# A change to a kernel

A Trainium2 kernel in raw Bass. Each change is traced through the code before it is run; then its result is given, and at the end why.

## The inputs

From the reference program:

~~~python
D_MODEL = 1024
BATCH = 1
SEQ = 256
DEPTH = 2
N_A_LAYERS = DEPTH // 2
N_B_LAYERS = DEPTH - N_A_LAYERS
D_FF = ((8 * D_MODEL // 3) + 127) // 128 * 128
CONV_WIDTH = 31
HEAD_DIM = 128
N_HEADS = D_MODEL // HEAD_DIM
MOBA_BLOCK = 256
MOBA_TOPK = 3
Q_CHUNK = 32
RMS_EPS = 1e-6
LN_EPS = 1e-5
MACARON_WEIGHT = 0.5
NEG_INF = -1e30
GRID_W = 64
NORM_EPS = 1e-6
NA_HEADS = 8
NA_HEAD_DIM = 64
NA_WIDTH = NA_HEADS * NA_HEAD_DIM
NA_KH_MAX = 8
NA_KW = 16
SSD_D_INNER = D_MODEL
SSD_HEAD_DIM = 64
SSD_HEADS = SSD_D_INNER // SSD_HEAD_DIM
SSD_GROUPS = 4
SSD_STATE = 128
SSD_CONV = 4
SSD_CHUNK = 128
SSD_CONV_DIM = SSD_D_INNER + 2 * SSD_GROUPS * SSD_STATE
DT_MIN = 0.001
DT_MAX = 0.1
EVEN_SPLITS = [NA_WIDTH, 2 * NA_WIDTH, 3 * NA_WIDTH,
               3 * NA_WIDTH + SSD_D_INNER,
               3 * NA_WIDTH + SSD_D_INNER + SSD_CONV_DIM]
EVEN_IN_WIDTH = 3 * NA_WIDTH + SSD_D_INNER + SSD_CONV_DIM + 2 * SSD_HEADS
EVEN_MIX_WIDTH = NA_WIDTH + SSD_D_INNER
def setup_inputs(seed=0):
    out = dict(first_inputs(seed))
    for name, value in second_inputs(seed + 1).items():
        if name != "x":
            out[name + "_2"] = value
    return out
def setup_inputs(seed=0):
    import zlib
    import numpy as np
    out = dict(_drawn_inputs(seed))
    spreads = {}
    factors = {'ffn_norm_post': 3.133,
     'kv_norm': 3.862,
     'even_mix_norm_2': 4.556,
     'na_q_norm_2': 8.0,
     'na_k_norm_2': 8.0,
     'na_rel_bias_2': 8.0,
     'ssd_conv_b_2': 8.0,
     'ssd_D_2': 200.0,
     'ssd_out_norm_2': 6.736,
     'odd_mix_norm_2': 8.0,
     'gqa_q_norm_2': 8.0,
     'gqa_k_norm_2': 8.0,
     'ffn_norm_2': 5.234}
    for name, (base, spread) in spreads.items():
        noise = np.random.default_rng([zlib.crc32(name.encode()), seed]).standard_normal(out[name].shape)
        drawn = base * np.exp(spread * noise) if base else spread * noise
        out[name] = __import__('jax').numpy.asarray(drawn.astype(out[name].dtype))
    for name, factor in factors.items():
        out[name] = (out[name] * factor).astype(out[name].dtype)
    return out
~~~

## The kernel

This version passes the check below. Parts that the changes do not touch are left out, as marked.

~~~python
from contextlib import ExitStack
import numpy as np
import concourse.bass as bass
from concourse import mybir
F32 = mybir.dt.float32
F32R = mybir.dt.float32r
ACT = mybir.ActivationFunctionType
ALU = mybir.AluOpType
AX = mybir.AxisListType
D = 1024
FF = 2816
NJ = FF // 256
# ... lines 13 to 25 left out
    at = 0
# ... lines 27 to 133 left out
SMALL = {}
N_SMALL = _layout(SMALL, [("naq", 64), ("nak", 64), ("gq", 64), ("gk", 64), ("dtb", 32), ("alog", 32), ("dskip", 16)])
# ... lines 136 to 148 left out
STAGES = ("a", "conv", "b", "c", "attn", "d", "even", "e", "odd", "f")
# ... lines 150 to 152 left out
ENTRY = {"a": "pre00", "conv": "mixpre0", "b": "pre01", "c": "pre10", "attn": "kv", "d": "pre11", "even": "evenmix",
         "e": "ffn0", "odd": "oddmix", "f": "ffn1"}
AFTER = {s: ENTRY[q] for s, q in zip(STAGES, STAGES[1:])}
POST = {"a": "post00", "conv": "mixpost0", "b": "post01", "c": "post10", "attn": "mixpost1", "d": "post11"}
# ... lines 157 to 162 left out
def pair_bank(j, t):
    return 4 * (1 - t) + j
# ... lines 165 to 170 left out
        self.sem, self.n, self.at = sem, 0, {}
# ... lines 172 to 182 left out
        self.engine, self.seen = engine, {}
    def wait_ge(self, steps, *step):
        if isinstance(self.engine, Silent):
            return
        n = steps.at[step]
        if self.seen.get(steps, 0) < n:
            self.engine.wait_ge(steps.sem, n)
            self.seen[steps] = n
class Room:
    pass
def spread(ap, at, n):
    dims = [list(d) for d in ap.ap]
    return bass.AP(tensor=ap.tensor, offset=ap.offset, ap=dims[:at] + [[0, n]] + dims[at:])
def build(nc, x_in, w_in, rows_in, small_in, cols_in, bias_in, taps_in, rpb_in, cst_in, out):
    ctx = ExitStack()
    with ctx:
        def sb(name, shape, dt=F32, stack=ctx):
            return stack.enter_context(nc.sbuf_tensor(name, shape, dt))
        every = []
        def steps(name):
            every.append(Steps(ctx.enter_context(nc.semaphore("s_" + name))))
            return every[-1]
        ps = ctx.enter_context(nc.psum_tensor("ps", [128, 4096], F32))
        def bank(b, n=1):
            return ps[:, 512 * b:512 * (b + n)]
# ... lines 208 to 212 left out
        xTh = sb("xTh", [128, 8, 2, 128], F32R)
        xTl = sb("xTl", [128, 8, 2, 128], F32R)
# ... lines 215 to 217 left out
        ident = sb("ident", [128, 128])
        cols = sb("cols", [128, N_COLS])
        small = sb("small", [128, N_SMALL])
# ... lines 221 to 224 left out
        def stat(name, n=1):
            if name not in stats:
                stats[name] = (sum(k for _, k in stats.values()), n)
            a, n = stats[name]
            assert a + n <= 512
            return st[:, a:a + n]
# ... lines 231 to 245 left out
        rooms = {}
# ... lines 247 to 314 left out
        with ExitStack() as ph:
            rooms["e"] = ffn_room("e", ph)
        with ExitStack() as ph:
            od = Room()
            od.qg = sb("qg", [128, 2, D], F32, ph)
            od.qTg = sb("qTg", [128, 8, 256], F32, ph)
            od.kd = sb("kd", [128, 2, 4, 2, 64], F32, ph)
            od.kTg = sb("kTg", [128, 4, 256], F32, ph)
            od.vg = sb("vg", [128, 2, 256], F32, ph)
# ... lines 324 to 329 stand in the diff
        with ExitStack() as ph:
            rooms["f"] = ffn_room("f", ph)
        hi, lo, lo_pool = steps("hi"), steps("lo"), steps("lo_pool")
        multiplied = steps("multiplied")
        projected, tail = steps("projected"), steps("tail")
        flipped, turned = steps("flipped"), steps("turned")
        formed = steps("formed")
        scored, valued = steps("scored"), steps("valued")
        squared, act_hi, silu, hT_hi = steps("squared"), steps("act_hi"), steps("silu"), steps("hT_hi")
        kept, exped, copied = steps("kept"), steps("exped"), steps("copied")
        act_lo, hT_lo, scaled, added, product = steps("act_lo"), steps("hT_lo"), steps("scaled"), steps("added"), steps("product")
        peaked, weighed, convolved, roped, made = steps("peaked"), steps("weighed"), steps("convolved"), steps("roped"), steps("made")
        mean, rstd, pooled = steps("mean"), steps("rstd"), steps("pooled")
        landed = [steps(f"landed{n}") for n in range(RAW)]
        gain_in = [steps(f"gain_in{n}") for n in range(NGAIN)]
        x_in0, x_in1, ident_in, cols_in_, small_in_ = (steps(n) for n in ("x0", "x1", "ident", "cols", "small"))
        bias_in_, taps_in_, stored = [steps(f"bias{n}") for n in range(3)], steps("taps"), steps("stored")
        const_in = {n: steps("in_" + n) for n in ("dm", "win", "tri", "mask", "sel", "cs", "dft")}
# ... lines 348 to 354 left out
            return wl[:, p % RAW, :].rearrange("p (k n) -> p k n", k=k)
        def halves(b, n=4):
            return bank(b).rearrange("p (k n) -> p k n", k=n)
        GROUPS = (2, 3, 0, 1)
        def M_of(u, r):
# ... lines 360 to 365 stand in the diff
        def hood_PT(i):
            return ev.cb[:, i % 2, :, :].rearrange("p (k h) n -> p k h n", k=2)
        def hood_bias(i):
            return ev.nab[:, i % 2, :, :, :]
        def hood_raw(i):
# ... lines 371 to 381 left out
        def table(part, name, n, at=0):
# ... lines 383 to 389 left out
            def fill(self, most, done):
                while most and self.room(done):
                    self.need(self.next + 1)
                    most -= 1
            def need(self, upto):
                while self.next < upto:
                    self.split(self.next)
                    self.next += 1
        def tensor_program(pe, on):
            emptied = {}
            def clear(*banks):
                for b in banks:
                    for s in emptied.pop(b, ()):
                        on.wait_ge(*s)
            def mm(o, lhs, rhs, start, stop):
                return pe.matmul(o, lhs, rhs, start=start, stop=stop, skip_group_check=False)
# ... lines 406 to 409 left out
            def transposes(b, sources, width=128):
                for k, s in enumerate(sources):
                    m = pe.transpose(bank(b)[:, width * k:width * k + 128], s, ident[:, :])
                return m
            def project(name, p, t, b, emptied_by, act=(xTh, xTl), bias=None, mid=None):
# ... lines 415 to 453 left out
            def down(stage, p, t, lhs, first, last, emptied_by, mid=None):
# ... lines 455 to 471 left out
            def turn_in(name, t):
                on.wait_ge(ident_in)
                on.wait_ge(scaled, name, t)
                for b in range(2):
                    clear(6 + b)
                    transposes(6 + b, [xn[:, t, 512 * b + 128 * k:512 * b + 128 * k + 128] for k in range(4)]).then_inc(*flipped(name, t, b))
                    emptied[6 + b] = [(act_lo, name, t, b)]
            def post_step(stage, t):
                return (product, "post", stage, t) if stage in POST else (added, stage, t)
            def ffn(f, beside=None):
# ... lines 482 to 484 left out
                def turn(j, ts):
# ... lines 486 to 532 left out
            def conv():
# ... lines 534 to 537 left out
                def glu(j, t, mid=None):
                    project("mixpre0", p0 + 2 * j, t, ffn_bank(j, t), (product, "conv", j, t),
                            bias=cv.bhl[:, 512 * j:512 * j + 512], mid=mid)
# ... lines 541 to 582 left out
                def begin(t):
                    for b in range(2):
                        on.wait_ge(kept, "ya", t, b)
                        clear(6 + b)
                        transposes(6 + b, [cv.ya[:, t, 512 * b + 128 * k:512 * b + 128 * k + 128] for k in range(4)]).then_inc(*flipped("convout", t, b))
# ... lines 588 to 592 left out
                for t in range(2):
                    for q in range(4):
                        p = p0 + 8 + q
                        if q % 2 == 0:
                            on.wait_ge(act_lo, "convout", t, q // 2)
# ... lines 598 to 608 left out
                        if t == 1:
                            m.then_inc(*multiplied(p))
                        elif q == 3:
                            m.then_inc(*tail("conv"))
                    emptied[2 * t] = emptied[2 * t + 1] = [post_step("conv", t)]
            def attention(tag, stage, n_pairs, M, W, q_of, k_of, v_of, beside):
                r = rooms[stage]
                def scores(i):
                    s = 2 * (i % 2)
                    clear(s, s + 1)
                    for t in range(2):
                        for hh in range(2):
# ... lines 621 to 627 stand in the diff
                    for kk in range(2):
                        ts = [t for t in range(2) if W[t] > 128 * kk]
                        clear(4 + kk)
                        for hh in range(2):
                            for t in ts:
                                m = pe.transpose(bank(4 + kk)[:, 256 * hh + 128 * t:256 * hh + 128 * t + 128],
                                                 r.sc[:, u, t, hh, 128 * kk:128 * kk + 128], ident[:, :])
                        m.then_inc(*turned(tag, i, kk))
                        emptied[4 + kk] = [(copied, tag, i, kk)]
                def values(i):
# ... lines 638 to 645 left out
                    m.then_inc(*valued(tag, i))
# ... lines 647 to 656 left out
            def close(stage, tag, pairs, first_act):
# ... lines 658 to 665 left out
            def attn():
# ... lines 667 to 678 left out
                def q_of(h, t):
                    on.wait_ge(copied, "qT", h // 4, h % 4 // 2)
                    return at.qT[:, h, 128 * t:128 * t + 128]
                def k_of(h, n):
                    on.wait_ge(copied, "kT", h // 4, h % 4 // 2)
                    return at.kT[:, h, 0:n]
                def v_of(h, kk):
                    on.wait_ge(copied, "vv", 1, 1)
                    return at.vv[:, kk, 128 * h:128 * h + 128]
# ... lines 688 to 690 left out
            def even():
# ... lines 692 to 773 left out
                def scores(i):
# ... lines 775 to 782 left out
                def turn(i, kk):
# ... lines 784 to 791 left out
                def values(i):
# ... lines 793 to 881 left out
                turn(3, 0)
                values(2)
                out_hood(0, 0)
                turn(3, 1)
                out_hood(0, 1)
                values(3)
                out_hood(1, 0)
                turn_in(AFTER["even"], 0)
# ... lines 890 to 899 stand in the diff
                    transposes(6 + t, [od.kd[:, t, k, :, :].rearrange("p a d -> p (a d)") for k in range(4)]).then_inc(*flipped("kg", t))
# ... lines 901 to 928 stand in the diff
            ffn("b")
            ffn("c")
            attn()
            ffn("d")
            even()
            ffn("e")
            odd()
# ... lines 936 to 939 left out
        def tmp_free(stage, t):
            before = [q for q in STAGES[:STAGES.index(stage)] if q in POST]
# ... lines 942 to 946 left out
        def filled(p, t):
            return (multiplied, p + 1) if t else (projected, p)
# ... lines 949 to 952 left out
        def scalar_program(act, on):
            def split(p):
# ... lines 955 to 957 left out
                act.activation(wh[:, p % RING, :], raw[:, p % RAW, :], ACT.Copy).then_inc(*hi(p))
# ... lines 959 to 974 left out
            def turn_in(name, t, dst=xTh, free=None):
                for b in range(2):
                    on.wait_ge(flipped, name, t, b)
                    if free:
                        on.wait_ge(*free)
                    act.activation(dst[:, 4 * b:4 * b + 4, t, :], halves(6 + b), ACT.Copy).then_inc(*act_hi(name, t, b))
            def seam(stage, t, done):
                if stage in POST:
                    post_stat(stage, t)
                if t == 1:
                    ring.fill(1, done)
                if stage in AFTER:
                    norm_stat(AFTER[stage], stage, t)
# ... lines 988 to 1005 left out
            def ffn(f, free, beside=None):
# ... lines 1007 to 1013 left out
                def turn(j, ts):
                    b = turn_bank(j, ts[0])
                    on.wait_ge(turned, f, j, ts[0])
                    if j >= 2:
                        on.wait_ge(multiplied, ffn_rows(f, j - 2))
                    u = slice(ts[0], ts[-1] + 1)
                    src = bank(b).rearrange("p (f t n) -> p f t n", f=2, t=2)[:, :, u, :]
                    act.activation(r.hTh[:, j % 2, :, u, :], src, ACT.Copy).then_inc(*hT_hi(f, j, ts[0]))
# ... lines 1022 to 1059 left out
            def conv():
# ... lines 1061 to 1140 left out
                turn_in("pre01", 0, free=(multiplied, p0 + 10))
                ring.fill(1, p0 + 12)
                seam("conv", 1, p0 + 12)
            def attention(tag, stage, n_pairs, M, W, oT, free, done, beside):
                r = rooms[stage]
                def scores(i):
                    u, s = i % 3, 2 * (i % 2)
# ... lines 1148 to 1155 stand in the diff
                        for hh in range(2):
                            e = act.activation(P[:, hh, :], S[:, hh, :], ACT.Exp, bias=r.sm[:, a + hh:a + hh + 1], accum_out=r.sm[:, a + 2 + hh:a + 3 + hh])
                        e.then_inc(*exped(tag, i, t))
                def turn(i):
                    s = i % 2
                    for kk in range(2):
                        first = 128 if W[0] <= 128 * kk else 0
                        on.wait_ge(turned, tag, i, kk)
                        if i >= 2:
                            on.wait_ge(valued, tag, i - 2)
                        act.activation(r.PT[:, s, kk, :, first:256], halves(4 + kk, 2)[:, :, first:256], ACT.Copy).then_inc(*copied(tag, i, kk))
                def values(i):
                    ob = 6 + i % 2
                    on.wait_ge(valued, tag, i)
                    on.wait_ge(*free)
                    if M == 128:
                        act.activation(oT[:, 2 * i:2 * i + 2, :, :], bank(ob).rearrange("p (h t n) -> p h t n", h=2, t=2), ACT.Copy).then_inc(*act_hi("o" + tag, i))
                    else:
                        act.activation(oT[:, i, :, :], bank(ob)[:, 0:256].rearrange("p (t n) -> p t n", t=2), ACT.Copy).then_inc(*act_hi("o" + tag, i))
# ... lines 1175 to 1186 left out
            def close(stage):
                p = FIRST[stage] + PIECES[stage] - 4
                ring.need(p + 4)
                seam(stage, 0, p)
                ring.fill(1, p + 3)
                turn_in(AFTER[stage], 0, free=(multiplied, p + 2))
                ring.fill(1, p + 4)
                seam(stage, 1, p + 4)
# ... lines 1195 to 1227 left out
            def head_stat(dst, src, n, *name):
                act.activation(dst, src.rearrange("p (h d) -> p h d", d=64), ACT.Square).then_inc(*squared(*name))
            def even():
# ... lines 1231 to 1309 left out
                def group_squares(l):
                    ss = stat(("ssd", l), 4)
# ... lines 1312 to 1320 left out
                def scores(i):
                    P, a = hood_P(i), 12 * (i % 3)
# ... lines 1323 to 1328 left out
                def turn(i, kk):
# ... lines 1330 to 1336 left out
                def values(i):
                    on.wait_ge(valued, "hood", i)
                    on.wait_ge(squared, "ssd", 1)
                    act.activation(ev.oTh[:, i, :, :], bank(5)[:, 0:256].rearrange("p (t n) -> p t n", t=2), ACT.Copy).then_inc(*act_hi("ohood", i))
# ... lines 1341 to 1447 left out
                turn(3, 1)
                values(3)
                ring.fill(1, p0 + 22)
                seam("even", 0, p0 + 22)
                turn_in(AFTER["even"], 0, free=(multiplied, p0 + 21))
                ring.fill(1, p0 + 23)
# ... lines 1454 to 1494 stand in the diff
            norm_stat("pre00", None, 1)
            ring.fill(2, 0)
            ffn("a", None, tables)
            conv()
            ffn("b", (multiplied, FIRST["conv"] + 11))
            ffn("c", input_free("b"))
            attn()
            ffn("d", (multiplied, FIRST["attn"] + 15))
# ... lines 1503 to 1506 left out
        def vector_program(dve, on):
            TT, TS, STT = dve.tensor_tensor, dve.tensor_scalar, dve.scalar_tensor_tensor
            def split(p):
                on.wait_ge(hi, p)
                TT(wl[:, p % RAW, :], raw[:, p % RAW, :], wh[:, p % RING, :].bitcast(F32), ALU.subtract).then_inc(*lo(p))
            ring = Ring(split)
            def pre_scale(name, stage, t, of=None):
                if name not in LATE:
                    on.wait_ge(rstd, of or name, t)
                on.wait_ge(gain_in[GAINS.index(name) % NGAIN], name)
                if of:
                    on.wait_ge(flipped, of, t, 1)
# ... lines 1519 to 1525 left out
                else:
                    STT(xn[:, t, :], x[:, t, :], stat(("r", of or name, t)), gain(name), ALU.mult, ALU.mult).then_inc(*scaled(name, t))
            def post_scale(stage, t):
                on.wait_ge(*summed(stage, t))
                if stage not in POST:
                    before = [q for q in STAGES[:STAGES.index(stage)]]
# ... lines 1532 to 1541 left out
            def turn_in(name, t, dst=(xTh, xTl)):
                for b in range(2):
                    on.wait_ge(act_hi, name, t, b)
                    u = slice(4 * b, 4 * b + 4)
                    TT(dst[1][:, u, t, :], halves(6 + b), dst[0][:, u, t, :].bitcast(F32), ALU.subtract).then_inc(*act_lo(name, t, b))
            def seam(stage, t, done):
# ... lines 1548 to 1570 left out
            def ffn(f, beside=None):
# ... lines 1572 to 1575 left out
                def turn(j, ts):
                    u = slice(ts[0], ts[-1] + 1)
                    src = bank(turn_bank(j, ts[0])).rearrange("p (f t n) -> p f t n", f=2, t=2)[:, :, u, :]
                    on.wait_ge(hT_hi, f, j, ts[0])
                    TT(r.hTl[:, j % 2, :, u, :], src, r.hTh[:, j % 2, :, u, :].bitcast(F32), ALU.subtract).then_inc(*hT_lo(f, j, ts[0]))
# ... lines 1581 to 1770 left out
            def close(stage):
                p = FIRST[stage] + PIECES[stage] - 4
                ring.need(p + 4)
                seam(stage, 0, p)
                ring.fill(1, p + 3)
                turn_in(AFTER[stage], 0)
                ring.fill(1, p + 4)
                seam(stage, 1, p + 4)
# ... lines 1779 to 1803 left out
            def head_sum(dst, n, *name):
                on.wait_ge(squared, *name)
                dve.tensor_reduce(stat(("ss", *name), n), dst, AX.X, ALU.add).then_inc(*peaked(*name))
            def head_scale(dst, src, n, *name):
                on.wait_ge(rstd, *name)
                TT(dst, src.rearrange("p (h d) -> p h d", d=64), spread(stat(("r", *name), n), 2, 64), ALU.mult).then_inc(*made(*name))
            def even():
# ... lines 1811 to 1924 left out
                def normed(l):
# ... lines 1926 to 1928 left out
                    rr = stat(("r", "ssd", l), 4)
# ... lines 1930 to 1938 left out
                def scores(i):
                    P, B, a = hood_P(i), hood_bias(i), 12 * (i % 3)
# ... lines 1941 to 1947 left out
                    for t in range(2):
                        S = bank(6, 2).rearrange("p (h t n) -> p h t n", h=2, t=2)[:, :, t, :]
# ... lines 1950 to 1953 left out
                def divide(i):
                    P, a = hood_P(i), 12 * (i % 3)
# ... lines 1956 to 1963 left out
                def values(i):
                    on.wait_ge(act_hi, "ohood", i)
                    TT(ev.oTl[:, i, :, :], bank(5)[:, 0:256].rearrange("p (t n) -> p t n", t=2), ev.oTh[:, i, :, :].bitcast(F32), ALU.subtract).then_inc(*act_lo("ohood", i))
# ... lines 1967 to 2059 left out
                values(2)
                ring.need(p0 + 24)
                ring.fill(1, p0 + 21)
                values(3)
                ring.fill(1, p0 + 22)
                seam("even", 0, p0 + 22)
                turn_in(AFTER["even"], 0)
                ring.fill(1, p0 + 23)
# ... lines 2068 to 2121 stand in the diff
            pre_scale("pre00", None, 1)
            ring.fill(2, 0)
            on.wait_ge(ident_in)
            TS(ones2[:, :], ident[0:2, :], 0.0, 1.0, ALU.mult, ALU.add).then_inc(*made("ones2"))
            ffn("a", tables)
            conv()
            ffn("b")
            ffn("c")
            attn()
            ffn("d")
            even()
            ffn("e")
            odd()
            ffn("f")
        def gpsimd_program(pool, on):
            def root(name, ss, mul, add, n=1):
                v, r = stat(("v", *name), n), stat(("r", *name), n)
                pool.tensor_scalar(v, ss, mul, add, ALU.mult, ALU.add).then_inc(*mean(*name))
                on.wait_ge(mean, *name)
                on.wait_ge(pooled, "mhalf")
                pool.tensor_tensor(r, v, mhalf[:, 0:n], ALU.pow).then_inc(*rstd(*name))
            def pre_root(name, t):
                on.wait_ge(squared, name, t)
                root((name, t), stat(("pre", name, t)), 1.0 / D, 1e-6)
            def post_root(stage, t):
                m = 4.0 if stage in HALF else 1.0
                on.wait_ge(squared, "post", stage, t)
                root(("post", stage, t), stat(("post", stage, t)), m / D, m * 1e-6)
            def seam(stage):
                for t in range(2):
                    if stage in POST:
                        post_root(stage, t)
                    if stage in AFTER:
                        pre_root(AFTER[stage], t)
# ... lines 2156 to 2160 left out
            def even():
                on.wait_ge(act_lo, "evenmix", 0, 1)
                pool.memset(ev.xp[:, :, 0:2], 0.0)
                pool.memset(ev.xp[:, :, 258:260], 0.0).then_inc(*pooled("xp"))
                def qk_root(j, t):
                    mul, add = (1.0 / 64, 1e-6) if j else (1.0, 64e-6)
                    on.wait_ge(peaked, "qk", j, t)
                    root(("qk", j, t), stat(("ss", "qk", j, t), 8), mul, add, 8)
                def entering(l):
# ... lines 2170 to 2172 left out
                    pool.tensor_tensor(xe_of(l).rearrange("p (h d) -> p h d", d=64), xn[:, 1 - l, :].rearrange("p (h d) -> p h d", d=64),
                                       spread(ev.dte[:, l, :], 2, 64), ALU.mult).then_inc(*pooled("xe", l))
                def skip():
# ... lines 2176 to 2179 left out
                    on.wait_ge(small_in_)
                    pool.tensor_tensor(x3, x3, spread(Dk, 2, 64), ALU.mult).then_inc(*pooled("xk"))
                def nab_mask(i):
                    raw_in = hood_raw(i)
                    on.wait_ge(nab_in[i % 2], i)
                    on.wait_ge(const_in["win"])
                    if i < 2:
                        on.wait_ge(formed, "decay", 7, 1)
                    else:
                        on.wait_ge(weighed, "hood", i - 2, 1)
                    for t in range(2):
                        B = raw_in[:, t, :, :]
                        rev = bass.AP(tensor=B.tensor, offset=B.offset + 63, ap=[list(B.ap[0]), [64, 8], [-1, 64]])
                        N8 = hood_bias(i)[:, t, :, :].rearrange("p h (j c) -> p (h j) c", c=64)
                        pool.tensor_tensor(N8, rev, spread(ev.win[:, 0, :], 1, 8), ALU.mult).then_inc(*pooled("nab_in", i, t))
                        on.wait_ge(pooled, "nab_in", i, t)
                        pool.tensor_tensor(N8, N8, spread(ev.win[:, 1, :], 1, 8), ALU.add).then_inc(*pooled("nab", i, t))
                def group_root(l):
                    on.wait_ge(squared, "ssd", l)
# ... lines 2199 to 2207 left out
                nab_mask(0)
                group_root(1)
                for i in range(1, 4):
                    nab_mask(i)
                seam("even")
            def odd():
                def head_root(name, n):
                    on.wait_ge(peaked, *name)
                    mul, add = (1.0 / 64, 1e-6) if name[0] == "kg" else (1.0, 64e-6)
                    root(name, stat(("ss", *name), n), mul, add, n)
                head_root(("kg", 0), 4)
                head_root(("qg", 0, 0), 8)
                head_root(("kg", 1), 4)
                head_root(("qg", 0, 1), 8)
                head_root(("qg", 1, 0), 8)
                head_root(("qg", 1, 1), 8)
                seam("odd")
            pool.memset(mhalf[:, :], -0.5).then_inc(*pooled("mhalf"))
            for t in range(2):
                pre_root("pre00", t)
            seam("a")
# ... lines 2229 to 2236 left out
        def sync_program(sp, on):
# ... lines 2238 to 2247 left out
            def load_gains(first, last):
                for i in range(first, last + 1):
                    if i >= NGAIN:
                        on.wait_ge(*gain_used(GAINS[i - NGAIN]))
                    sp.dma_start(gains[:, i % NGAIN, :], spread(rows_in[i, :], 0, 128)).then_inc(*gain_in[i % NGAIN](GAINS[i], by=16))
            def constant(dst, name, n, step):
                a = CST[name][0]
                sp.dma_start(dst, cst_in[:, a:a + n]).then_inc(*const_in[step](by=16))
            def nab_load(i):
# ... lines 2257 to 2262 left out
                dst = hood_raw(i)
# ... lines 2264 to 2330 left out
        for program, engine in programs:
# ... lines 2332 to 2353 left out
~~~

## The check

Each version is built for the chip and then run in the instruction-level simulator with its race detector on. The run must end, and the outputs must be finite and agree with the reference within bounds. A version can fail by a data race, a semaphore race, a deadlock, NaN or inf, wrong values, a read of memory that it has not written, or a refusal by the build. The simulator fills memory that was never written with NaN and refuses most reads of bytes that still belong to an earlier tile. The race detector takes semaphore waits and drains, with what follows from them, as order. Queue order serves between TensorE's matmuls and transposes, except in the row-tile case below; on another engine it does not order a compute instruction's write after an earlier compute instruction's read, whatever the distance. It also counts as data races, when nothing orders them, two engines on one PSUM bank and 32-partition quadrant, reads included; two matmuls from different row tiles of one tiling mode into one bank and quadrant; and two Pool instructions in which different Q7 cores both read or both write the same 16 partitions, the cores being counted from each operand's start partition. A wait on an engine's compute instruction covers its earlier compute instructions. Most reads of SBUF or PSUM bytes last written under another tensor's name are refused, padding included.

## Change 1, to the kernel above

~~~diff
--- before.py
+++ after.py
@@ -324,6 +324,7 @@
             od.kg = sb("kg", [128, 2, 256], F32, ph)
             od.r1 = sb("r1", [128, 512], F32, ph)
             od.r2 = sb("r2", [128, 512], F32, ph)
+            od.sq = sb("qsq", [128, 512], F32, ph)
             od.cs = sb("cs", [128, 2, 2, 64], F32, ph)
             od.gcs = sb("gcs", [128, 2, 2, 2, 64], F32, ph)
             rooms["odd"] = attention_room("g", ph)
@@ -360,6 +361,8 @@
             return ev.xc[:, 4 * (u % 2) + 2 * r:4 * (u % 2) + 2 * r + 2, :].rearrange("p c (u n) -> p (c u) n", u=2)
         def xe_of(l):
             return ev.xc[:, 12 - 4 * l:16 - 4 * l, :].rearrange("p c n -> p (c n)")
+        def gqa_turn_bank(j, t):
+            return 7 if j else 6 + t
         def hood_P(i):
             a = (8, 12, 4)[i % 3]
             return ev.xc[:, a:a + 4, :].rearrange("p (t h) n -> p t h n", t=2)
@@ -621,7 +624,7 @@
                             lhs, rhs = q_of(2 * i + hh, t), k_of(2 * i + hh, W[t])
                             m = mm(bank(s + hh)[:, 256 * t:256 * t + W[t]], lhs, rhs, True, True)
                     m.then_inc(*scored(tag, i))
-                    emptied[s] = emptied[s + 1] = [(exped, tag, i, 1) if tag == "gqa" else (weighed, tag, i, 1)]
+                    emptied[s] = emptied[s + 1] = [(weighed, tag, i, 1)]
                 def turn(i):
                     u = i % 3
                     on.wait_ge(made, tag, i)
@@ -890,10 +893,11 @@
                 out_hood(1, 1)
             def odd():
                 p0 = FIRST["odd"]
-                def kv_part(t, mid=None):
-                    project("oddmix", p0, t, pair_bank(0, t), (copied, "vg", t), mid=mid)
-                def q_part(j, t, b, mid=None):
-                    project("oddmix", p0 + 2 + 2 * j, t, b, (made, "qg", j, t), mid=mid)
+                r = rooms["odd"]
+                def kv_part(t):
+                    project("oddmix", p0, t, 2 * t, (copied, "vg", t))
+                def q_part(j, t, mid=None):
+                    project("oddmix", p0 + 2 + 2 * j, t, (1, 3, 0, 1)[2 * j + t], (roped, "qg", j, t), mid=mid)
                 def kv_turn(t):
                     on.wait_ge(roped, "kg", t)
                     clear(6 + t)
@@ -901,28 +905,92 @@
                     emptied[6 + t] = [(copied, "kTg", t)]
                 def q_turn(j, t):
                     on.wait_ge(roped, "qg", j, t)
-                    clear(6 + t)
-                    transposes(6 + t, [od.qg[:, t, 512 * j + 128 * k:512 * j + 128 * k + 128] for k in range(4)]).then_inc(*flipped("qg", j, t))
-                    emptied[6 + t] = [(copied, "qTg", j, t)]
+                    b = gqa_turn_bank(j, t)
+                    clear(b)
+                    transposes(b, [od.qg[:, t, 512 * j + 128 * k:512 * j + 128 * k + 128] for k in range(4)]).then_inc(*flipped("qg", j, t))
+                    emptied[b] = [(copied, "qTg", j, t)]
+                def scores(i):
+                    on.wait_ge(copied, "kTg", 1)
+                    for t in range(2):
+                        on.wait_ge(copied, "qTg", i // 4, t)
+                        clear(4 + t)
+                        for hh in range(2):
+                            u = slice(64 * hh, 64 * hh + 64)
+                            m = mm(bank(4 + t)[:, 256 * hh:256 * hh + 256], od.qTg[u, i, 128 * t:128 * t + 128], od.kTg[u, i // 2, :], True, True)
+                        m.then_inc(*scored("gqa", i, t))
+                        emptied[4 + t] = [(exped, "gqa", i, t)]
+                def turn(i, kk):
+                    on.wait_ge(made, "gqa", i)
+                    clear(6)
+                    for hh in range(2):
+                        for t in range(2):
+                            m = pe.transpose(bank(6)[:, 256 * hh + 128 * t:256 * hh + 128 * t + 128],
+                                             r.sc[:, i % 3, t, hh, 128 * kk:128 * kk + 128], ident[:, :])
+                    m.then_inc(*turned("gqa", i, kk))
+                    emptied[6] = [(copied, "gqa", i, kk)]
+                def values(i):
+                    clear(7)
+                    for hh in range(2):
+                        for kk in range(2):
+                            on.wait_ge(copied, "gqa", i, kk)
+                            m = mm(bank(7)[64 * hh:64 * hh + 64, 0:256], od.vg[:, kk, 64 * (i // 2):64 * (i // 2) + 64],
+                                   r.PT[:, i % 2, kk, hh, :], kk == 0, kk == 1)
+                    m.then_inc(*valued("gqa", i))
+                    emptied[7] = [(act_lo, "ogqa", i)]
+                def out(q, t, mid=None):
+                    on.wait_ge(act_lo, "ogqa", 2 * q + 1)
+                    down("odd", p0 + 6 + q, t, lambda k: (xTh[:, 2 * q + k, t, :], xTl[:, 2 * q + k, t, :]), q == 0, q == 3, post_step("odd", t), mid)
+                def keys():
+                    kv_turn(0)
+                    kv_turn(1)
+                    q_turn(0, 0)
                 kv_part(0)
-                q_part(0, 0, 5, lambda: turn_in("oddmix", 1))
+                q_part(0, 0, lambda: turn_in("oddmix", 1))
                 kv_part(1)
-                q_part(0, 1, 1)
-                q_part(1, 0, 4, lambda: [kv_turn(t) for t in range(2)])
-                for t in range(2):
-                    q_turn(0, t)
-                def q_of(h, t):
-                    on.wait_ge(copied, "qTg", h // 8, t)
-                    return od.qTg[64 * (h % 2):64 * (h % 2) + 64, h // 2, 128 * t:128 * t + 128]
-                def k_of(h, n):
-                    on.wait_ge(copied, "kTg", 1)
-                    return od.kTg[64 * (h % 2):64 * (h % 2) + 64, h // 4, 0:n]
-                def v_of(h, kk):
-                    on.wait_ge(copied, "vg", 1)
-                    return od.vg[:, kk, 64 * (h // 4):64 * (h // 4) + 64]
-                attention("gqa", "odd", 8, 64, [256, 256], q_of, k_of, v_of,
-                          {0: lambda: q_part(1, 1, 7), 3: lambda: [q_turn(1, t) for t in range(2)]})
-                close("odd", "ogqa", 8, None)
+                q_part(0, 1)
+                q_part(1, 0, keys)
+                q_turn(0, 1)
+                q_part(1, 1, lambda: scores(0))
+                scores(1)
+                turn(0, 0)
+                q_turn(1, 0)
+                turn(0, 1)
+                scores(2)
+                turn(1, 0)
+                values(0)
+                turn(1, 1)
+                q_turn(1, 1)
+                scores(3)
+                turn(2, 0)
+                values(1)
+                turn(2, 1)
+                scores(4)
+                out(0, 0)
+                turn(3, 0)
+                values(2)
+                turn(3, 1)
+                out(0, 1)
+                scores(5)
+                turn(4, 0)
+                values(3)
+                turn(4, 1)
+                out(1, 0)
+                scores(6)
+                turn(5, 0)
+                values(4)
+                turn(5, 1)
+                out(1, 1)
+                scores(7)
+                turn(6, 0)
+                values(5)
+                turn(6, 1)
+                out(2, 0)
+                turn(7, 0)
+                values(6)
+                turn(7, 1)
+                out(2, 1, lambda: values(7))
+                out(3, 0)
+                out(3, 1, lambda: turn_in(AFTER["odd"], 0))
             turn_in("pre00", 0)
             ffn("a", spectrum)
             conv()
@@ -1148,8 +1216,8 @@
                     for t in range(2):
                         a = 12 * u + 6 * t
                         P = r.sc[:, u, t, :, 0:W[t]]
-                        S = P if tag != "gqa" else bank(s, 2).rearrange("p (h t n) -> p h t n", h=2, t=2)[:, :, t, 0:W[t]]
-                        on.wait_ge(peaked, tag, i, t if tag != "gqa" else 1)
+                        S = P
+                        on.wait_ge(peaked, tag, i, t)
                         on.wait_ge(scored, tag, i)
                         if i >= 3:
                             on.wait_ge(turned, tag, i - 3, 1)
@@ -1454,41 +1522,102 @@
                 seam("even", 1, p0 + 24)
             def odd():
                 p0 = FIRST["odd"]
-                def q_stat(j, t, b):
+                r = rooms["odd"]
+                def kv_stat(t):
+                    on.wait_ge(*filled(p0, t))
+                    head_stat(od.kg[:, t, :].rearrange("p (h d) -> p h d", d=64), bank(2 * t)[:, 0:256], 4, "kg", t)
+                def v_copy(t):
+                    on.wait_ge(made, "kg", t)
+                    act.activation(od.vg[:, t, :], bank(2 * t)[:, 256:512], ACT.Copy).then_inc(*copied("vg", t))
+                def k_copy(t):
+                    on.wait_ge(flipped, "kg", t)
+                    act.activation(od.kTg[:, :, 128 * t:128 * t + 128], halves(6 + t), ACT.Copy).then_inc(*copied("kTg", t))
+                def q_stat(j, t):
+                    n = 2 * j + t
                     on.wait_ge(*filled(p0 + 2 + 2 * j, t))
-                    head_stat(od.qg[:, t, 512 * j:512 * j + 512].rearrange("p (h d) -> p h d", d=64), bank(b), 8, "qg", j, t)
+                    if n:
+                        on.wait_ge(peaked, "qg", (n - 1) // 2, (n - 1) % 2)
+                    head_stat(od.sq[:, :].rearrange("p (h d) -> p h d", d=64), bank((1, 3, 0, 1)[n]), 8, "qg", j, t)
                 def q_turn(j, t):
                     on.wait_ge(flipped, "qg", j, t)
-                    act.activation(od.qTg[:, 4 * j:4 * j + 4, 128 * t:128 * t + 128], halves(6 + t), ACT.Copy).then_inc(*copied("qTg", j, t))
-                def kv_part(t, done):
-                    b = pair_bank(0, t)
-                    on.wait_ge(*filled(p0, t))
-                    head_stat(od.kg[:, t, :].rearrange("p (h d) -> p h d", d=64), bank(b)[:, 0:256], 4, "kg", t)
-                    ring.fill(1, done)
-                    on.wait_ge(made, "kg", t)
-                    act.activation(od.vg[:, t, :], bank(b)[:, 256:512], ACT.Copy).then_inc(*copied("vg", t))
+                    act.activation(od.qTg[:, 4 * j:4 * j + 4, 128 * t:128 * t + 128], halves(gqa_turn_bank(j, t)), ACT.Copy).then_inc(*copied("qTg", j, t))
+                def scores(i):
+                    for t in range(2):
+                        a = 12 * (i % 3) + 6 * t
+                        rr = stat(("r", "qg", i // 4, t), 8)[:, 2 * (i % 4):2 * (i % 4) + 2]
+                        on.wait_ge(peaked, "gqa", i, t)
+                        if i >= 3:
+                            on.wait_ge(turned, "gqa", i - 3, 1)
+                        for hh in range(2):
+                            e = act.activation(r.sc[:, i % 3, t, hh, :], bank(4 + t)[:, 256 * hh:256 * hh + 256], ACT.Exp,
+                                               bias=r.sm[:, a + hh:a + hh + 1], scale=rr[:, hh:hh + 1], accum_out=r.sm[:, a + 2 + hh:a + 3 + hh])
+                        e.then_inc(*exped("gqa", i, t))
+                def turn(i):
+                    for kk in range(2):
+                        on.wait_ge(turned, "gqa", i, kk)
+                        if i >= 2:
+                            on.wait_ge(valued, "gqa", i - 2)
+                        act.activation(r.PT[:, i % 2, kk, :, :], halves(6, 2), ACT.Copy).then_inc(*copied("gqa", i, kk))
+                def values(i):
+                    on.wait_ge(valued, "gqa", i)
+                    on.wait_ge(multiplied, p0 + 5)
+                    act.activation(xTh[:, i, :, :], bank(7)[:, 0:256].rearrange("p (t n) -> p t n", t=2), ACT.Copy).then_inc(*act_hi("ogqa", i))
                 ring.need(p0 + 2)
-                kv_part(0, p0)
+                kv_stat(0)
+                ring.fill(1, p0)
                 ring.need(p0 + 4)
                 turn_in("oddmix", 1, free=input_free("e"))
-                q_stat(0, 0, 5)
+                q_stat(0, 0)
+                v_copy(0)
                 ring.fill(1, p0)
-                kv_part(1, p0 + 2)
-                q_stat(0, 1, 1)
-                ring.fill(1, p0 + 4)
+                kv_stat(1)
+                q_stat(0, 1)
+                ring.fill(1, p0 + 2)
+                v_copy(1)
                 ring.need(p0 + 6)
-                for t in range(2):
-                    on.wait_ge(flipped, "kg", t)
-                    act.activation(od.kTg[:, :, 128 * t:128 * t + 128], halves(6 + t), ACT.Copy).then_inc(*copied("kTg", t))
-                q_stat(1, 0, 4)
-                for t in range(2):
-                    q_turn(0, t)
-                def q_turns():
-                    for t in range(2):
-                        q_turn(1, t)
-                attention("gqa", "odd", 8, 64, [256, 256], xTh, (multiplied, p0 + 5), lambda i: p0 + (6 if i else 4),
-                          {1: lambda: q_stat(1, 1, 7), 3: q_turns})
-                close("odd")
+                ring.fill(1, p0 + 2)
+                k_copy(0)
+                k_copy(1)
+                q_turn(0, 0)
+                q_stat(1, 0)
+                q_turn(0, 1)
+                ring.fill(2, p0 + 4)
+                scores(0)
+                q_stat(1, 1)
+                q_turn(1, 0)
+                scores(1)
+                turn(0)
+                scores(2)
+                turn(1)
+                values(0)
+                q_turn(1, 1)
+                scores(3)
+                turn(2)
+                ring.fill(1, p0 + 6)
+                values(1)
+                ring.need(p0 + 10)
+                scores(4)
+                turn(3)
+                values(2)
+                ring.fill(1, p0 + 6)
+                scores(5)
+                turn(4)
+                ring.fill(1, p0 + 7)
+                values(3)
+                scores(6)
+                turn(5)
+                values(4)
+                scores(7)
+                ring.fill(1, p0 + 8)
+                turn(6)
+                values(5)
+                turn(7)
+                values(6)
+                values(7)
+                seam("odd", 0, p0 + 8)
+                ring.fill(1, p0 + 9)
+                turn_in(AFTER["odd"], 0, free=(tail, "odd"))
+                seam("odd", 1, p0 + 10)
             norm_stat("pre00", None, 0)
             turn_in("pre00", 0)
             ring.fill(2, 0)
@@ -2068,54 +2197,119 @@
                 seam("even", 1, p0 + 24)
             def odd():
                 p0 = FIRST["odd"]
-                on.wait_ge(const_in["cs"])
-                on.wait_ge(small_in_)
-                on.wait_ge(act_lo, "oddmix", 0, 1)
-                for m, name in enumerate(("gq", "gk")):
-                    g64 = small[:, SMALL[name][0]:SMALL[name][0] + 64]
-                    turned64 = bass.AP(tensor=g64.tensor, offset=g64.offset + 1, ap=[list(g64.ap[0]), [0, 2], [2, 32], [-1, 2]])
-                    TT(od.gcs[:, m, 0, :, :], od.cs[:, 0, :, :], spread(g64, 1, 2), ALU.mult)
-                    v = TT(od.gcs[:, m, 1, :, :].rearrange("p t (m u) -> p t m u", u=2),
-                           od.cs[:, 1, :, :].rearrange("p t (m u) -> p t m u", u=2), turned64, ALU.mult)
-                v.then_inc(*made("gcs"))
+                r = rooms["odd"]
+                def tables_of_gains():
+                    on.wait_ge(const_in["cs"])
+                    on.wait_ge(small_in_)
+                    on.wait_ge(act_lo, "oddmix", 0, 1)
+                    for m, name in enumerate(("gq", "gk")):
+                        g64 = small[:, SMALL[name][0]:SMALL[name][0] + 64]
+                        turned64 = bass.AP(tensor=g64.tensor, offset=g64.offset + 1, ap=[list(g64.ap[0]), [0, 2], [2, 32], [-1, 2]])
+                        TT(od.gcs[:, m, 0, :, :], od.cs[:, 0, :, :], spread(g64, 1, 2), ALU.mult)
+                        v = TT(od.gcs[:, m, 1, :, :].rearrange("p t (m u) -> p t m u", u=2),
+                               od.cs[:, 1, :, :].rearrange("p t (m u) -> p t m u", u=2), turned64, ALU.mult)
+                    v.then_inc(*made("gcs"))
+                before = []
                 def rope(m, src, n, t, dst, *name):
-                    a, b = (r[:, 0:64 * n].rearrange("p (h d) -> p h d", d=64) for r in (od.r1, od.r2))
+                    a, b = (r_[:, 0:64 * n].rearrange("p (h d) -> p h d", d=64) for r_ in (od.r1, od.r2))
                     sw = bass.AP(tensor=src.tensor, offset=src.offset + 1, ap=[list(src.ap[0]), [64, n], [2, 32], [-1, 2]])
                     on.wait_ge(made, "gcs")
-                    on.wait_ge(made, *name)
+                    if before:
+                        on.wait_ge(roped, *before[-1])
+                    before.append(name)
                     TT(b.rearrange("p h (m u) -> p h m u", u=2), sw, spread(od.gcs[:, m, 1, t, :].rearrange("p (m u) -> p m u", u=2), 1, n), ALU.mult)
                     TT(a, src, spread(od.gcs[:, m, 0, t, :], 1, n), ALU.mult).then_inc(*made("rope", *name))
                     on.wait_ge(made, "rope", *name)
                     for dd in dst:
                         v = TT(dd, a, b, ALU.add)
                     v.then_inc(*roped(*name))
-                def q_part(j, t):
-                    return od.qg[:, t, 512 * j:512 * j + 512].rearrange("p (h d) -> p h d", d=64)
-                def q_scale_rope(j, t, b):
-                    head_scale(q_part(j, t), bank(b), 8, "qg", j, t)
-                    rope(0, q_part(j, t), 8, t, [q_part(j, t)], "qg", j, t)
-                def kv_part(t, done):
+                def k_part(t):
                     dst = od.kg[:, t, :].rearrange("p (h d) -> p h d", d=64)
                     head_sum(dst, 4, "kg", t)
-                    ring.fill(1, done)
-                    head_scale(dst, bank(pair_bank(0, t))[:, 0:256], 4, "kg", t)
+                def k_rope(t):
+                    dst = od.kg[:, t, :].rearrange("p (h d) -> p h d", d=64)
+                    head_scale(dst, bank(2 * t)[:, 0:256], 4, "kg", t)
+                    on.wait_ge(made, "kg", t)
                     rope(1, dst, 4, t, [od.kd[:, t, :, 0, :], od.kd[:, t, :, 1, :]], "kg", t)
+                def q_rope(j, t):
+                    b = (1, 3, 0, 1)[2 * j + t]
+                    on.wait_ge(squared, "qg", j, t)
+                    rope(0, bank(b).rearrange("p (h d) -> p h d", d=64), 8, t,
+                         [od.qg[:, t, 512 * j:512 * j + 512].rearrange("p (h d) -> p h d", d=64)], "qg", j, t)
+                    head_sum(od.sq[:, :].rearrange("p (h d) -> p h d", d=64), 8, "qg", j, t)
+                def scores(i):
+                    for t in range(2):
+                        a = 12 * (i % 3) + 6 * t
+                        rr = stat(("r", "qg", i // 4, t), 8)[:, 2 * (i % 4):2 * (i % 4) + 2]
+                        on.wait_ge(scored, "gqa", i, t)
+                        dve.tensor_reduce(r.sm[:, a:a + 2], bank(4 + t).rearrange("p (h n) -> p h n", h=2), AX.X, ALU.max, negate=True).then_inc(*made("peak", i, t))
+                        on.wait_ge(rstd, "qg", i // 4, t)
+                        on.wait_ge(made, "peak", i, t)
+                        TT(r.sm[:, a:a + 2], r.sm[:, a:a + 2], rr, ALU.mult).then_inc(*peaked("gqa", i, t))
+                def scale(i):
+                    for t in range(2):
+                        a = 12 * (i % 3) + 6 * t
+                        on.wait_ge(exped, "gqa", i, t)
+                        dve.reciprocal(r.sm[:, a + 4:a + 6], r.sm[:, a + 2:a + 4]).then_inc(*made("rc", "gqa", i, t))
+                        on.wait_ge(made, "rc", "gqa", i, t)
+                        for hh in range(2):
+                            P = r.sc[:, i % 3, t, hh, :]
+                            v = TS(P, P, r.sm[:, a + 4 + hh:a + 5 + hh], None, ALU.mult)
+                    v.then_inc(*made("gqa", i))
+                def values(i):
+                    on.wait_ge(act_hi, "ogqa", i)
+                    TT(xTl[:, i, :, :], bank(7)[:, 0:256].rearrange("p (t n) -> p t n", t=2), xTh[:, i, :, :].bitcast(F32), ALU.subtract).then_inc(*act_lo("ogqa", i))
                 ring.need(p0 + 2)
-                kv_part(0, p0)
+                ring.fill(1, p0)
+                turn_in("oddmix", 1)
+                tables_of_gains()
+                k_part(0)
                 ring.need(p0 + 4)
-                turn_in("oddmix", 1)
-                head_sum(q_part(0, 0), 8, "qg", 0, 0)
+                k_rope(0)
+                q_rope(0, 0)
                 ring.fill(1, p0)
-                q_scale_rope(0, 0, 5)
-                kv_part(1, p0 + 2)
-                head_sum(q_part(0, 1), 8, "qg", 0, 1)
-                ring.fill(1, p0 + 4)
-                q_scale_rope(0, 1, 1)
+                k_part(1)
+                q_rope(0, 1)
+                k_rope(1)
+                ring.fill(1, p0 + 2)
                 ring.need(p0 + 6)
-                head_sum(q_part(1, 0), 8, "qg", 1, 0)
-                attention("gqa", "odd", 8, 64, [256, 256], (xTh, xTl), False, None, lambda i: p0 + (6 if i else 4),
-                          {0: lambda: q_scale_rope(1, 0, 4), 1: lambda: head_sum(q_part(1, 1), 8, "qg", 1, 1), 2: lambda: q_scale_rope(1, 1, 7)})
-                close("odd")
+                ring.fill(1, p0 + 2)
+                q_rope(1, 0)
+                ring.fill(2, p0 + 4)
+                scores(0)
+                q_rope(1, 1)
+                scores(1)
+                scale(0)
+                scores(2)
+                scale(1)
+                values(0)
+                scores(3)
+                scale(2)
+                ring.fill(1, p0 + 6)
+                values(1)
+                ring.need(p0 + 10)
+                scores(4)
+                scale(3)
+                values(2)
+                ring.fill(1, p0 + 6)
+                scores(5)
+                scale(4)
+                ring.fill(1, p0 + 7)
+                values(3)
+                scores(6)
+                scale(5)
+                values(4)
+                scores(7)
+                scale(6)
+                ring.fill(1, p0 + 8)
+                values(5)
+                scale(7)
+                values(6)
+                values(7)
+                seam("odd", 0, p0 + 8)
+                ring.fill(1, p0 + 9)
+                turn_in(AFTER["odd"], 0)
+                seam("odd", 1, p0 + 10)
             pre_scale("pre00", None, 0)
             turn_in("pre00", 0)
             ring.fill(2, 0)
~~~

### Trace

1. The hunks in order.
- Line 324: new SBUF tensor `od.sq`, [128, 512] fp32, 2 KiB per partition, in the odd room.
- Line 360: `gqa_turn_bank(j, t)` gives 6, 7 for j=0 and 7, 7 for j=1.
- Lines 621 and 1148: the "gqa" branches leave the shared `attention`.
- TensorE `odd`: kv projections go to banks 0 and 2, q projections to banks 1, 3, 0, 1. It has its own `scores` (banks 4+t), `turn` (bank 6), `values` (bank 7) and `out`. `attention` and `close` are no longer called.
- ScalarE `odd`: q squares go to `od.sq`. Exp reads bank 4+t with `scale=rr`. Copies come out of banks 6 and 7. The ring calls, `seam` and `turn_in(..., free=(tail, "odd"))` are written out.
- VectorE `odd`: `tables_of_gains` moves, `rope` waits on the previous `roped`, q is roped straight from PSUM without normalising, and `scores`, `scale`, `values` are new.

2. The score matmuls, old layout. In `attention`, `mm(bank(s + hh)[:, 256 * t:256 * t + W[t]], lhs, rhs, True, True)` took `q_of(2i+hh, t)`, which starts at partition `64 * (h % 2)`. So hh=0 (partitions 0-63) wrote bank s and hh=1 (partitions 64-127) wrote bank s+1. Each row tile had a bank of its own.

3. The score matmuls, new layout. The line is `u = slice(64 * hh, 64 * hh + 64)`, then `mm(bank(4 + t)[:, 256 * hh:256 * hh + 256], od.qTg[u, i, 128 * t:128 * t + 128], od.kTg[u, i // 2, :], True, True)`.
- i=0, t=0, hh=0: both operands on partitions 0-63, K=64, M=128, output bank 4, columns 0-255, partitions 0-127.
- i=0, t=0, hh=1: both operands on partitions 64-127, K=64, M=128, output bank 4, columns 256-511, partitions 0-127.
- t=1 repeats this in bank 5. i=3 and i=7 have the same banks and partitions, with `kTg` heads 1 and 3.
The Trainium skill, "TensorE: Matmul & The Clock Gate", states that the row tile follows the partition at which the operands start. The two matmuls are therefore row tiles 0 and 64 of one tiling, writing one bank in all four quadrants.

4. Does anything order the hh=0 matmul before the hh=1 matmul? The waits in `scores` are `copied "kTg" 1`, `copied "qTg"` and `clear(4 + t)`, all ahead of the `for hh` loop. Inside the loop only `mm` is issued, and `mm` is a bare `pe.matmul`. The increment `scored("gqa", i, t)` hangs on the second matmul only, and TensorE never waits on it. Queue order is all that remains, and the check does not accept it across row tiles. The Trainium skill, "PSUM — Partial Sum Buffer", states that different row tiles may not access one bank together, that software must separate them, and that disjoint columns do not avoid a collision. This pair is a data race on every schedule, first at `scores(0)`, the `mid` of `q_part(1, 1)`.

5. Is the odd stage stopped earlier by the build? `on.wait_ge` looks up `steps.at[step]`. The step `(tail, "odd")` must be made by `down`, whose body is left out. New operands: the VectorE `TT` in `rope` has one PSUM input (`sw` or `src`) and one SBUF input from `od.gcs`. `sw` has four dims, as before. Exp takes a PSUM input with [128,1] fp32 bias and scale from SBUF. Pool touches only `st` and `mhalf`. None of these is illegal. The SBUF total cannot be formed from the printed lines.

6. Are banks 0 to 3 shared before `scores(0)`?
- Bank 0: ScalarE `kv_stat(0)` reads it, VectorE `head_scale` reads it after `rstd` (which follows `peaked`, `squared`), and `v_copy(0)` waits on `made "kg" 0`. `q_part(1, 0)` overwrites it with `(copied, "vg", 0)` registered as the emptying step.
- Bank 1: `q_stat(0, 0)` reads, then `q_rope` waits on `squared "qg" 0 0`. `q_part(1, 1)` has `(roped, "qg", 0, 0)` registered, which covers both VectorE reads.
The `clear` inside `project` is left out. With it, each hand-over is closed by the named step.

7. `od.sq`. The first writer is `q_stat(0, 0)`, all 512 columns, before `head_sum` waits on `squared`. For n=1, 2, 3 the next write waits on `peaked "qg"` of n-1, the reduce that read it. That wait closes the reuse.

8. `od.r1` and `od.r2`. VectorE order is kg0, qg00, qg01, kg1, qg10, qg11. Each `rope` waits on `roped` of the previous name before writing `b` and `a`. The write after read is covered by that line. The removed `made, *name` wait returns in `k_rope`, and q has `squared` in its place.

9. Can the waits form a cycle before `scores(0)`? Pool order is kg0, qg00, kg1, qg01, qg10, qg11. VectorE makes `peaked` kg0, then needs `rstd` kg0, makes qg00, kg1, qg01, then needs `rstd` kg1, which needs only `peaked` qg00 and kg1. Both come earlier. ScalarE `q_stat(0, 1)` needs `peaked` qg00, and `v_copy(1)` needs `made` kg1, which follows `q_rope(0, 1)` and so `squared` qg01, issued before `v_copy(1)`. No cycle shows. TensorE `keys()` needs `roped` kg1, and bank 6 is cleared by `copied "kTg" 0` before `q_turn(0, 0)`. The `ring.need` and `ring.room` waits rest on left-out lines.

10. Later places, briefly.
- ScalarE issues `q_turn(1, 0)` before `scores(1)` and `turn(0)`. TensorE issues `turn(0, 0)`, `q_turn(1, 0)`, `turn(0, 1)`. `flipped "qg" 1 0` needs `made "gqa" 0`, which VectorE gives after its `scores(1)`. That needs `scored` 1, which needs `exped` 0, issued before ScalarE's `q_turn(1, 0)`. VectorE's `q_rope(1, 1)` needs `q_stat(1, 1)`, also earlier. The chain resolves.
- `values` writes bank 7 at partitions 0-63 and 64-127 with K=128: column tiles on different quadrants, one row tile.
- Banks 4 and 5: VectorE max, then Exp after `peaked`, then `clear` on `exped`, an ordered chain.
- Arithmetic: bias is -max·r and scale is r with r>0, so Exp gives exp(r·(s-max)). The per-head norm commutes with the rope, and `rr` picks heads 2(i%4)+hh of group i//4, matching head 2i+hh.

11. Weighing. The row-tile pair of steps 3 and 4 is certain: two K=64 matmuls from partitions 0 and 64 into bank 4 with no semaphore between them, on the first call of `scores`. Nothing printed fails earlier. A missing `(tail, "odd")` step, a space overflow or a ring deadlock is only possible and rests on unseen lines. The forecast is a data race in PSUM bank 4 at `scores(0)`.

Verdict before the run: it fails with a data race (chance of passing: 4 in 100).

### Result

The version failed with a data race.

~~~text
PsumBankConflict: PSUM bank conflict (core 0): PE WRITE(ps) and the earlier PE WRITE(ps) both use PSUM bank 4, partitions 0-31, and nothing orders them: the earlier instruction is PE instruction #6619 and engine PE is only synchronized with PE instructions through #6590. PSUM collision: two Tensor Engine matmuls from different row tiles (stationary operands at SBUF partitions 0 and 64, tiling mode 64x128) write the same PSUM bank quadrant (partitions 0-127 and 0-127) without ordering. The PE array runs different row tiles of one tiling mode concurrently; on trn2 this is NRT error 1004 (PSUM_COLLISION) at 4 or more fp32 columns per matmul and silently wrong sums at 1-2 columns.
Prior Instruction I-7280 :  PE Matmult wait:S[s_copied]>=85 out=[dt.float32@ps_set+2048:[[4096, 128], [1, 256]]] in=[dt.float32@kTg_set:[[1024, 64], [1, 256]], dt.float32@qTg_set:[[2048, 64], [1, 128]]] start_tensor_calc=True stop_tensor_calc=True tile_size=(64, 128) tile_position=(0, 0) 
Current Instruction I-7281 :  PE Matmult out=[dt.float32@ps_set+2304:[[4096, 128], [1, 256]]] in=[dt.float32@kTg_set+65536:[[1024, 64], [1, 256]], dt.float32@qTg_set+131072:[[2048, 64], [1, 128]]] start_tensor_calc=True stop_tensor_calc=True tile_size=(64, 128) tile_position=(64, 0)  update:S[s_scored]++1
~~~

## Trying a fix

Steps 3 and 4 found it: instructions I-7280 and I-7281 are the hh=0 and hh=1 matmuls of `scores(0)`, t=0, at `ps+2048` and `ps+2304`, tile positions (0, 0) and (64, 0). A TensorE wait between them orders both; bank 5 gets it too.

~~~diff
--- before.py
+++ after.py
@@ -336,4 +336,5 @@
         flipped, turned = steps("flipped"), steps("turned")
         formed = steps("formed")
+        halved = steps("halved")
         scored, valued = steps("scored"), steps("valued")
         squared, act_hi, silu, hT_hi = steps("squared"), steps("act_hi"), steps("silu"), steps("hT_hi")
@@ -918,4 +919,7 @@
                             u = slice(64 * hh, 64 * hh + 64)
                             m = mm(bank(4 + t)[:, 256 * hh:256 * hh + 256], od.qTg[u, i, 128 * t:128 * t + 128], od.kTg[u, i // 2, :], True, True)
+                            if hh == 0:
+                                m.then_inc(*halved(i, t))
+                                on.wait_ge(halved, i, t)
                         m.then_inc(*scored("gqa", i, t))
                         emptied[4 + t] = [(exped, "gqa", i, t)]
~~~

Each hh=1 matmul now starts after a wait on its hh=0 partner, so neither bank 4 nor bank 5 sees two unordered row tiles. The separate semaphore has one waiter, TensorE, whose next increment follows that wait. The wait needs only an issued matmul, so it adds no cycle. Left risks are hidden faults: `(tail, "odd")`, the ring fills, and the 2 KiB shift of `od.cs` against its load. The odds are moderately good. Chance of passing: 70 in 100.

The patched version passed the check.

The pass confirms that the wait on `halved` orders each pair and that no second fault was hidden: `(tail, "odd")`, the ring fills and the shifted `od.cs` all held. The patched version was not run on a chip. The patch cures the fault and keeps the change's layout. It gives up the overlap of the two row tiles. The other place to mend is the layout: one bank for each `hh`, with the readers' waits moved to suit.

## Why change 1 failed

Different row tiles of one tiling mode run concurrently and must not write one bank and quadrant unordered, disjoint columns included. The rule comes from the message and from the Trainium skill, "PSUM — Partial Sum Buffer". The old `attention` was protected by `bank(s + hh)`, one bank per row tile.

A chip would be harmed (not run): at 256 fp32 columns per matmul the skill page gives error 1004.

The trace in hindsight. The forecast was right, and steps 3 and 4 decided it. Steps 5, 6 and 9 rested on left-out lines (`down`, the `clear` in `project`, the ring). The failing run reached `scores`, so the build had accepted `(tail, "odd")` and the SBUF total. It stopped there, so it left step 10 untested. The patched version ran to the end with the change's other hunks in place: no deadlock or further race showed, and the outputs agreed with the reference within bounds, which bears out the chains and arithmetic of step 10.

To carry over. When a change reassigns PSUM banks for matmuls whose operands start in different row tiles (here K=64, partitions 0 and 64), list the bank, the output quadrants and the operands' start partition for each pair with no wait or drain between: two row tiles of one tiling mode need separate banks, separate quadrants of one bank, or a semaphore wait or an explicit drain between them, and separate columns of one bank and quadrant do not suffice.
